# A change to a kernel

A Trainium2 kernel in Tile. Each change is traced through the code before it is run; then its result is given, and at the end why.

## The reference

~~~python
import numpy as np
def setup_inputs():
    batch, seq, d_model, r = 16, 512, 768, 16
    return {
        "x": np.random.randn(batch, seq, d_model).astype(np.float32),
        "A": np.random.randn(d_model, r).astype(np.float32) * 0.1,
        "B": np.random.randn(r, d_model).astype(np.float32) * 0.1,
        "scale": 0.5,
    }
def reference(x: np.ndarray, A: np.ndarray, B: np.ndarray, scale: float) -> np.ndarray:
    lora = np.matmul(np.matmul(x, A), B)
    return (x + scale * lora).astype(np.float32)
import numpy as _np_drawn
_drawn = setup_inputs
def setup_inputs():
    _np_drawn.random.seed(5108608)
    return _drawn()
~~~

## The kernel

This version passes the check below.

~~~python
from contextlib import ExitStack
import concourse.bass as bass
import concourse.tile as tile
from concourse import bass_utils, mybir
from concourse.bass import ds, ts
from concourse._compat import with_exitstack
MM_DT = mybir.dt.float16
PARTS = [8, 8, 16, 16, 16]
GROUP = 8
SUB = 4
APART = 4
SETS, SET = 3, 4
@with_exitstack
def kernel_body(
    ctx: ExitStack,
    tc: tile.TileContext,
    x: bass.AP,
    A: bass.AP,
    B: bass.AP,
    scale: bass.AP,
    out: bass.AP,
):
    nc = tc.nc
    fp32 = mybir.dt.float32
    P = 128
    Q = 32
    NQ = P // Q
    x2 = x.flatten_outer_dims()
    out2 = out.flatten_outer_dims()
    T, D = x2.shape
    R = A.shape[1]
    NC = D // 64
    NG = sum(PARTS) // GROUP
    PAIRS = GROUP // 2
    assert sum(PARTS) * P == T and NG * GROUP == sum(PARTS)
    sc = float(scale)
    def sb(name, shape, dtype):
        return nc.alloc_sbuf_tensor(name, shape, dtype).ap()
    def ps(name, shape):
        return nc.alloc_psum_tensor(name, shape, fp32).ap()
    ROOM = sum(PARTS[:-1])
    x_all = sb("x_sb", [P, ROOM, D], fp32)
    a_rows = sb("a_rows", [P, 64 * R], fp32)
    a_t = sb("a_t", [P, 2, R, Q], fp32)
    w_one = sb("w_one", [Q, NC, 2, R], MM_DT)
    b_rows = sb("b_rows", [P, D], fp32)
    b_half = sb("b_half", [P, D], MM_DT)
    pick = sb("pick", [P, NQ, Q], MM_DT)
    w_bd = sb("w_bd", [P, NC, 2, P], MM_DT)
    b_mm = sb("b_mm", [P, D], MM_DT)
    xn = sb("xn", [P, GROUP, D], MM_DT)
    xt = sb("xt", [P, GROUP, D], MM_DT)
    y_bd = sb("y_bd", [P, GROUP, P], MM_DT)
    lora = [ps(f"lora_ps{i}", [P, 2, D]) for i in range(2)]
    y_ps = ps("ps_yt", [P, GROUP, Q])
    sems = []
    def sem(name):
        sems.append(nc.alloc_semaphore(name))
        return sems[-1]
    parts = []
    where = []
    tok = 0
    for i, S in enumerate(PARTS):
        parts.append(tok)
        where += [(i, s) for s in range(S)]
        tok += S * P
    def memory(t2, i, s, n):
        S = PARTS[i]
        return t2[ds(parts[i], S * P), :].rearrange("(p s) d -> p s d", s=S)[:, ds(s, n), :]
    def held(i, s, n):
        return tiles(where.index((i, s)), n)
    def tiles(t, n):
        return x_all[:, ds(t % ROOM, n), :]
    LOADS = [
        (0, 0, 2), (0, 2, 6), (1, 0, 8), (2, 0, 8), (2, 8, 8), (3, 0, 16), (4, 0, 8), (4, 8, 8)
    ]
    s_load = [sem(f"s_load{k}") for k in range(len(LOADS))]
    def load_of(t):
        i, s = where[t]
        return next(k for k, ld in enumerate(LOADS) if ld[0] == i and ld[1] <= s < ld[1] + ld[2])
    assert SETS * SET == NC
    s_a, s_b = sem("s_a"), sem("s_b")
    s_ready, s_brows, s_pick = sem("s_ready"), sem("s_brows"), sem("s_pick")
    s_w, s_bh, s_bp, s_bm = sem("s_w"), sem("s_bh"), sem("s_bp"), sem("s_bm")
    s_first, s_narrow, s_turned, s_taken = sem("s_first"), sem("s_narrow"), sem("s_turned"), sem("s_taken")
    s_y, s_spread, s_lora = sem("s_y"), sem("s_spread"), sem("s_lora")
    s_free = [sem(f"s_free{p}") for p in range(PAIRS)]
    s_out0, s_out1, s_raise = sem("s_out0"), sem("s_out1"), sem("s_raise")
    s_sum, s_out = tc.alloc_semaphore("s_sum"), tc.alloc_semaphore("s_out")
    MMS = 2 * NC
    STORES = [(0, 0, 8), (1, 0, 8), (2, 0, 16), (3, 0, 16), (4, 0, 16)]
    STORED = [where.index((i, s + n - 1)) // GROUP for i, s, n in STORES]
    section = ExitStack()
    section.enter_context(tc.tile_critical(sync_engine=mybir.EngineType.Pool, no_gpsimd_drain=True))
    def on_sync(e):
        def load(k):
            ld = LOADS[k]
            e.dma_start(out=held(*ld), in_=memory(x2, *ld)).then_inc(s_load[k], 16)
        def summed(k):
            e.wait_ge(s_sum, k + 1)
            if STORED[k] + 1 < NG:
                e.sem_inc(s_free[PAIRS - 1], 1)
        def store(k, done):
            st = STORES[k]
            e.dma_start(out=memory(out2, *st), in_=held(*st)).then_inc(done, 16)
        load(0)
        load(1)
        e.wait_ge(s_ready, 1)
        blocks = A.rearrange("(c e) r -> c (e r)", e=64)
        for c in range(SETS):
            e.dma_start(
                out=a_rows[c : SET * SET : SET, :], in_=blocks[ds(c * SET, SET), :]
            ).then_inc(s_a, 16)
        e.wait_ge(s_brows, 1)
        e.dma_start(out=b_rows[0 : R * APART : APART, :], in_=B).then_inc(s_b, 16)
        for k in range(2, len(LOADS) - 2):
            load(k)
        for p in range(2, PAIRS):
            e.sem_inc(s_free[p], 1)
        summed(0)
        summed(1)
        e.wait_ge(s_lora, 2 * PAIRS + 2)
        store(0, s_out0)
        store(1, s_out1)
        e.wait_ge(s_out0, 16)
        load(len(LOADS) - 2)
        e.wait_ge(s_out1, 16)
        load(len(LOADS) - 1)
        for k in range(2, len(STORES)):
            summed(k)
            if k == 2:
                e.wait_ge(s_raise, 6)
            if k + 1 < len(STORES):
                store(k, s_out)
    here = set()
    def narrowed(e, copy, g, first, n=SUB):
        t = g * GROUP + first
        for k in dict.fromkeys(load_of(t + k) for k in range(n)):
            if (e, k) not in here:
                here.add((e, k))
                e.wait_ge(s_load[k], 16)
        if g:
            e.wait_ge(s_taken, g)
        ins = copy(out=xn[:, ds(first, n), :], in_=tiles(t, n))
        ins.then_inc(s_narrow if g else s_first if first else s_a, 1)
    def on_gpsimd(e):
        e.memset(a_rows[0:Q], 0.0).then_inc(s_ready, 1)
        e.memset(b_rows, 0.0).then_inc(s_brows, 1)
        e.memset(pick, 0.0).then_inc(s_pick, 1)
        e.memset(w_bd.rearrange("p c k m -> p (c k m)").bitcast(fp32), 0.0)
        e.memset(y_bd.rearrange("p s m -> p (s m)").bitcast(fp32), 0.0).then_inc(s_ready, 1)
        e.wait_ge(s_pick, 1)
        e.affine_select(
            out=pick, in_=pick, compare_op=mybir.AluOpType.not_equal, fill=1.0, base=0,
            pattern=[[0, NQ], [-APART, Q]], channel_multiplier=1,
        ).then_inc(s_pick, 1)
        narrowed(e, e.tensor_copy, 0, 0, SUB // 2)
        e.wait_ge(s_pick, 2)
        e.wait_ge(s_b, 16)
        e.tensor_copy(out=b_half, in_=b_rows).then_inc(s_bh, 1)
        e.wait_ge(s_ready, 3)
        e.tensor_copy(
            out=w_one.rearrange("i (c e) k r -> i c e (k r)", c=SETS),
            in_=a_t[0:Q].rearrange("i k r (e c) -> i c e (k r)", c=SET)[:, 0:SETS, 0:SET, :],
        ).then_inc(s_w, 1)
        e.wait_ge(s_w, 1)
        for b in range(NQ):
            e.tensor_copy(
                out=w_bd[ds(b * Q, Q), :, :, ds(b * Q, R)], in_=w_one
            ).then_inc(s_w, 1)
            e.wait_ge(s_w, b + 2)
        for g in range(1, NG):
            narrowed(e, e.tensor_copy, g, SUB)
    def on_scalar(e):
        narrowed(e, e.copy, 0, SUB // 2, SUB // 2)
        narrowed(e, e.copy, 0, SUB)
        e.wait_ge(s_bp, 1)
        e.copy(out=b_mm, in_=lora[0][:, 0, :]).then_inc(s_bm, 1)
        for g in range(NG):
            if g + 1 < NG:
                narrowed(e, e.copy, g + 1, 0)
            e.wait_ge(s_y, g + 1)
            for b in range(NQ):
                q = ds(b * Q, Q)
                last = e.mul(out=y_bd[q, :, q], in_=y_ps[q, :, :], mul=sc)
            last.then_inc(s_spread, 1)
    def on_vector(e):
        e.wait_ge(s_a, SETS * 16 + 1)
        e.transpose(
            out=a_t[0:Q].rearrange("i k r c -> i (k r) c"),
            in_=a_rows[0:Q].rearrange("c (i k r) -> c (k r) i", k=2, r=R),
        ).then_inc(s_ready, 1)
        def turned(first, n):
            ts = [v[:, ds(first, n), :].bitcast(fp32) for v in (xt, xn)]
            return e.transpose(out=ts[0], in_=ts[1])
        def summed(g, p):
            xs = tiles(g * GROUP + 2 * p, 2)
            e.wait_ge(s_lora, g * PAIRS + p + 1)
            ins = e.tensor_tensor(out=xs, in0=xs, in1=lora[p % 2], op=mybir.AluOpType.add)
            if p + 1 == PAIRS and g in STORED:
                ins.then_inc(s_sum, 1)
            elif g + 1 < NG or p + 2 < PAIRS:
                ins.then_inc(s_free[p], 1)
        for h in range(2):
            e.wait_ge(s_first, h + 1)
            ins = turned(h * SUB, SUB)
        ins.then_inc(s_turned, 1)
        for g in range(NG):
            if g + 1 < NG:
                e.wait_ge(s_y, g + 1)
                e.wait_ge(s_narrow, 2 * (g + 1))
                turned(0, GROUP).then_inc(s_turned, 1)
            for p in range(PAIRS):
                summed(g, p)
    def on_tensor(e):
        xv = xt.rearrange("p s (c j k) -> p s c j k", c=NC, k=2)
        def projected(first, last):
            for m in range(first, last):
                c, k = divmod(m, 2)
                mm = e.matmul(
                    y_ps, w_bd[:, c, k, :], xv[:, :, c, :, k],
                    start=(m == 0), stop=(m == MMS - 1),
                )
                if m == 0:
                    mm.then_inc(s_turned, -1)
                if m == 1:
                    mm.then_inc(s_taken, 1)
                if m == MMS - 1:
                    mm.then_inc(s_y, 1)
        def raised(p):
            if p == 0:
                e.wait_ge(s_spread, 1)
            free = s_free[(p + 2) % PAIRS]
            e.wait_ge(free, 1)
            t = lora[p % 2]
            mms = []
            for k in range(2):
                for n0, w in ((0, 512), (512, 256)) if k == 0 else ((0, 256), (256, 512)):
                    mms.append(e.matmul(
                        t[:, k, ds(n0, w)], y_bd[:, 2 * p + k, :], b_mm[:, ds(n0, w)],
                        start=True, stop=True,
                    ))
            if p == 0:
                mms[0].then_inc(s_raise, 1)
                mms[2].then_inc(s_spread, -1)
            mms[1].then_inc(free, -1)
            mms[-1].then_inc(s_lora, 1)
        e.wait_ge(s_pick, 2)
        e.wait_ge(s_bh, 1)
        for n0, w in ((0, 512), (512, 256)):
            last = e.matmul(
                lora[0][:, 0, ds(n0, w)], pick.rearrange("p b r -> p (b r)"),
                b_half[:, ds(n0, w)], start=True, stop=True,
            )
        last.then_inc(s_bp, 1)
        e.wait_ge(s_w, 1 + NQ)
        e.wait_ge(s_turned, 1)
        projected(0, MMS)
        e.wait_ge(s_bm, 1)
        with e.Fori(0, NG - 1):
            raised(0)
            raised(1)
            e.wait_ge(s_turned, 1)
            projected(0, MMS // 2)
            raised(2)
            raised(3)
            projected(MMS // 2, MMS)
        for p in range(PAIRS):
            raised(p)
    on_sync(nc.sync)
    on_gpsimd(nc.gpsimd)
    on_scalar(nc.scalar)
    on_vector(nc.vector)
    on_tensor(nc.tensor)
    nums = [s.num for s in sems]
    assert nums == list(range(nums[0], nums[0] + len(nums)))
    nc.scalar.wait_ge(s_out, (len(STORES) - 3) * 16)
    nc.gpsimd.wait_ge(s_sum, len(STORED))
    nc.gpsimd.sem_clear(range(nums[0], nums[-1] + 1))
    section.close()
    nc.sync.dma_start(out=memory(out2, *STORES[-1]), in_=held(*STORES[-1]))
_INS = ['x', 'A', 'B', 'scale']
_OUTS = [((16, 512, 768), 'float32')]
_NUMBERS = {'scale': 0.5}
def kernel(**inputs):
    import numpy as _np
    import concourse.bacc as _bacc
    import concourse.tile as _tile
    from concourse import mybir as _mybir
    from concourse.bass_utils import run_bass_kernel_spmd as _run
    nc = _bacc.Bacc("TRN2", target_bir_lowering=False, num_devices=1)
    arrays, args = {}, []
    for name in _INS:
        if name in _NUMBERS:
            args.append(_NUMBERS[name])
            continue
        a = _np.ascontiguousarray(inputs[name])
        if a.dtype.kind in "iu":
            a = a.astype(_np.int64)
        arrays[f"in_{name}_dram"] = a
        args.append(nc.dram_tensor(f"in_{name}_dram", a.shape, _mybir.dt.from_np(a.dtype), kind="ExternalInput").ap())
    for i, (shape, dtype) in enumerate(_OUTS):
        dt = _mybir.dt.from_np(_np.dtype(dtype))
        args.append(nc.dram_tensor(f"out_{i}_dram", shape, dt, kind="ExternalOutput").ap())
    with _tile.TileContext(nc) as tc:
        kernel_body(tc, *args)
    r = _run(nc, [arrays], core_ids=[0])
    got = tuple(r.results[0][f"out_{i}_dram"] for i in range(len(_OUTS)))
    return got[0]
~~~

## The check

Each version is built for the chip and then run in the instruction-level simulator with its race detector on. The run must end, and the outputs must be finite and agree with the reference within bounds. A version can fail by a data race, a semaphore race, a deadlock, NaN or inf, wrong values, a read of memory that it has not written, or a refusal by the build. The simulator fills memory that was never written with NaN and refuses most reads of bytes that still belong to an earlier tile. Tile gives a tile its slot at its first write; tiles of one tag take their slots in the order in which the code first writes them, while other ready work may be reordered; a deadlock over slots is found when the kernel is built.

## Change 1, to the kernel above

~~~diff
--- before.py
+++ after.py
@@ -39,6 +39,8 @@
     def ps(name, shape):
         return nc.alloc_psum_tensor(name, shape, fp32).ap()
     ROOM = sum(PARTS[:-1])
+    with nc.sbuf_tensor("x_first", [P, 2, D], fp32) as first:
+        x_first = first.ap()
     x_all = sb("x_sb", [P, ROOM, D], fp32)
     a_rows = sb("a_rows", [P, 64 * R], fp32)
     a_t = sb("a_t", [P, 2, R, Q], fp32)
@@ -90,6 +92,8 @@
     MMS = 2 * NC
     STORES = [(0, 0, 8), (1, 0, 8), (2, 0, 16), (3, 0, 16), (4, 0, 16)]
     STORED = [where.index((i, s + n - 1)) // GROUP for i, s, n in STORES]
+    first = nc.sync.dma_start(out=x_first, in_=memory(x2, *LOADS[0])).then_inc(s_load[0], 16)
+    tc.no_tile_sem_insts.add(first.ins.name)
     section = ExitStack()
     section.enter_context(tc.tile_critical(sync_engine=mybir.EngineType.Pool, no_gpsimd_drain=True))
     def on_sync(e):
@@ -103,7 +107,6 @@
         def store(k, done):
             st = STORES[k]
             e.dma_start(out=memory(out2, *st), in_=held(*st)).then_inc(done, 16)
-        load(0)
         load(1)
         e.wait_ge(s_ready, 1)
         blocks = A.rearrange("(c e) r -> c (e r)", e=64)
@@ -274,7 +277,6 @@
     on_tensor(nc.tensor)
     nums = [s.num for s in sems]
     assert nums == list(range(nums[0], nums[0] + len(nums)))
-    nc.scalar.wait_ge(s_out, (len(STORES) - 3) * 16)
     nc.gpsimd.wait_ge(s_sum, len(STORED))
     nc.gpsimd.sem_clear(range(nums[0], nums[-1] + 1))
     section.close()
~~~

### Trace

1. The hunks in order.
   - Hunk 1 opens `nc.sbuf_tensor("x_first", [P, 2, D], fp32)`, keeps its AP and closes it before `x_all` is allocated.
   - Hunk 2 issues load 0 into `x_first` on the sync queue, with +16 on `s_load[0]`, ahead of the critical section, and puts that instruction in `tc.no_tile_sem_insts`.
   - Hunk 3 drops `load(0)` from `on_sync`.
   - Hunk 4 drops `nc.scalar.wait_ge(s_out, (len(STORES) - 3) * 16)`, a wait for 32.

2. Who writes the bytes that group 0 reads? `held(0, 0, 2)` is `x_all[:, 0:2, :]`, and the load now names `x_first`. The context manager frees its tensor on exit, and the next allocation is `x_all`. `x_first` takes 2*768*4 = 6144 bytes per partition, and `x_all` takes 48*768*4 = 147456. With the freed start address reused, `x_first` covers exactly slots 0 and 1, since [2, D] is contiguous in both. The placement relies on the freed range being handed out at once; nothing is allocated between. Total space does not grow.

3. Is the read ordered after the load? For t = 0, n = 2, `load_of(0)` and `load_of(1)` give k = 0, so gpsimd runs `e.wait_ge(s_load[0], 16)` before its copy. Scalar's first call has t = 2, n = 2, which is k = 1. Its second has t = 4, also k = 1. Only gpsimd reads slots 0 and 1 early, and it waits for the full 16, which means all data has landed.

4. Can the vector add on slots 0 and 1 overtake the load? `summed(0, 0)` waits `s_lora` >= 1. That follows `raised(0)`, which follows `s_spread`, `s_y`, and the projection after `s_turned`. The transposes wait `s_first` and `s_a` = 49. The 49 is 3*16 from the A loads plus 1 from `narrowed(g=0, first=0)` on gpsimd, because the increment expression picks `s_a` there. That copy stands behind `s_load[0]`. Store 0 and the reload of slots 0..7 come later still, the reload behind `s_out0` = 16. The data order closes.

5. Does the early DMA upset `s_load[0]` itself? It has one incrementer, one wait at 16, and a clear by gpsimd after that wait on the same engine. `no_tile_sem_insts` leaves the hand-written increment as the only one. The DMA is traced before the section and has no input from it, so no cycle arises. The name `first` is rebound, but the nested functions take `first` as a parameter, so nothing captures the wrong object. Sync's next instructions, `load(1)` and `e.wait_ge(s_ready, 1)`, do not depend on load 0.

6. Which increments lose their wait in hunk 4? In `on_sync`, k = 2 and k = 3 run `store(k, s_out)`, each +16, total 32. For k = 4, `k + 1 < len(STORES)` is false, so the last store is issued after `section.close()` without `s_out`. The removed line was the only wait on `s_out`.

7. Does something else stand behind those two stores? `nc.gpsimd.wait_ge(s_sum, len(STORED))` waits for 5 sums, which are vector increments and say nothing of stores. The final store sits on the same sync queue and reads tiles 64..79 (slots 16..31). Store 3 is part 3, tiles 32..47, and store 2 tiles 16..31; no shared bytes force an order. The Trainium skill's page "DMA: Bandwidth & Descriptors" says completion is not FIFO per issuing engine.

8. Does the loose increment meet anything? `s_out` comes from `tc.alloc_semaphore`, not from `sem(...)`, so it is outside `sem_clear(range(nums[0], nums[-1] + 1))`. Its release belongs to the context's tail, a drain and barrier. `s_sum` still has its final wait on gpsimd before that tail. `s_out` had its wait on scalar, which would hold scalar at the barrier until both stores landed; now no engine waits on `s_out`. If the tail clears its own semaphores, that clear may be unordered with the 32 increments. The tail's code is not printed, so this is inferred from the split between the two kinds of semaphore.

9. Would values suffer? Stores 2 and 3 write disjoint DRAM rows, and no later instruction overwrites their slots: the reloads hit slots 0..15, store 2 reads 16..31, store 3 reads 32..47. The vector sums for part 4 go to slots 16..31 only if tiles 64..79 exist there; 64 % 48 = 16.

10. Correction to steps 7 and 9: `sum(PARTS)` is 64, so part 4 is tiles 48..63, slots 0..15. Loads 6 and 7 refill those, and the last store reads them. Slots 16..47 are never rewritten, so the outputs stay right.

11. Weighing: the alias and early load close on `e.wait_ge(s_load[k], 16)`. The open place is `s_out`, incremented by two DMAs with no wait before the end of the kernel. The forecast is a semaphore race between those increments and the tail's clear. A pass remains possible if the tail does not touch `s_out` or orders the sync DMAs.

Verdict before the run: it fails with a semaphore race (chance of passing: 30 in 100).

### Result

The version read memory that it had not written, or went out of bounds.

~~~text
RuntimeError: Attempt to read data for sbuf tensor x_sb (id: 7) accessed memory that's potentially conflicting with
  - x_first (line 42, id: 6)
~~~

## Trying a fix

The simulator refuses a read made through `x_sb` (id 7) because the bytes belong to `x_first` (id 6), the tensor of line 42. Hunk 1 frees `x_first` before `x_all` is allocated, so its 2*768*4 = 6144 bytes per partition become slots 0 and 1 of `x_all`. Hunk 2 then writes load 0 under the name `x_first`. The first reader of those slots is likely gpsimd's `narrowed(e, e.tensor_copy, 0, 0, SUB // 2)`, which reads them as `tiles(0, 2)`, hence through `x_sb`. Its wait for 16 on `s_load[0]` orders the bytes but does not change their owner. The line that sets it off is `out=x_first`. The repair has to write and read one tensor. Naming `held(*LOADS[0])` does that for `narrowed` and `summed` alike, whereas a second live tensor would need both readers changed.

~~~diff
--- before.py
+++ after.py
@@ -40,6 +40,4 @@
         return nc.alloc_psum_tensor(name, shape, fp32).ap()
     ROOM = sum(PARTS[:-1])
-    with nc.sbuf_tensor("x_first", [P, 2, D], fp32) as first:
-        x_first = first.ap()
     x_all = sb("x_sb", [P, ROOM, D], fp32)
     a_rows = sb("a_rows", [P, 64 * R], fp32)
@@ -93,5 +91,5 @@
     STORES = [(0, 0, 8), (1, 0, 8), (2, 0, 16), (3, 0, 16), (4, 0, 16)]
     STORED = [where.index((i, s + n - 1)) // GROUP for i, s, n in STORES]
-    first = nc.sync.dma_start(out=x_first, in_=memory(x2, *LOADS[0])).then_inc(s_load[0], 16)
+    first = nc.sync.dma_start(out=held(*LOADS[0]), in_=memory(x2, *LOADS[0])).then_inc(s_load[0], 16)
     tc.no_tile_sem_insts.add(first.ins.name)
     section = ExitStack()
~~~

Load 0 now writes slots 0 and 1 as `x_sb`, so the ownership conflict disappears and the space total stays as it was. The early DMA and the section now share a tensor, so Tile may add a dependency on an instruction listed in `tc.no_tile_sem_insts`, which could be refused or never be met. The 32 increments on `s_out` also remain without a wait and may race at the end. These two open risks make a pass a little less likely than not. Chance of passing: 42 in 100.

The patched version was refused by the build.

~~~text
AssertionError: I-399: dep I-55 has no proc
  line 305, in kernel: with _tile.TileContext(nc) as tc:
~~~

### A second try, on top of the first

The ownership message is gone, so the first cause held; its patch exposed the dependency that the alias had hidden. Line 305 only names the Tile context. I-399 depends on I-55, which has no proc. I-55 is likely the early load and I-399 the critical section or the final store, since both touch `x_all`. The load writes `x_all` in Tile's sight, while `tc.no_tile_sem_insts.add(first.ins.name)` denies it a Tile semaphore to wait on. The load must be an ordinary Tile DMA, ordered before the section by Tile; its increment of `s_load[0]` and gpsimd's wait on it then go. Separately, hunk 4 leaves stores 2 and 3 with 2*16 = 32 increments of `s_out` and no wait on it; that wait returns as well.

~~~diff
--- before.py
+++ after.py
@@ -91,6 +91,5 @@
     STORES = [(0, 0, 8), (1, 0, 8), (2, 0, 16), (3, 0, 16), (4, 0, 16)]
     STORED = [where.index((i, s + n - 1)) // GROUP for i, s, n in STORES]
-    first = nc.sync.dma_start(out=held(*LOADS[0]), in_=memory(x2, *LOADS[0])).then_inc(s_load[0], 16)
-    tc.no_tile_sem_insts.add(first.ins.name)
+    nc.sync.dma_start(out=held(*LOADS[0]), in_=memory(x2, *LOADS[0]))
     section = ExitStack()
     section.enter_context(tc.tile_critical(sync_engine=mybir.EngineType.Pool, no_gpsimd_drain=True))
@@ -138,5 +137,5 @@
         t = g * GROUP + first
         for k in dict.fromkeys(load_of(t + k) for k in range(n)):
-            if (e, k) not in here:
+            if k and (e, k) not in here:
                 here.add((e, k))
                 e.wait_ge(s_load[k], 16)
@@ -276,4 +275,5 @@
     nums = [s.num for s in sems]
     assert nums == list(range(nums[0], nums[0] + len(nums)))
+    nc.scalar.wait_ge(s_out, (len(STORES) - 3) * 16)
     nc.gpsimd.wait_ge(s_sum, len(STORED))
     nc.gpsimd.sem_clear(range(nums[0], nums[-1] + 1))
~~~

The load now has a Tile semaphore, so the dependency can be met, and Pool, the section's sync engine, should wait for it before gpsimd copies slots 0 and 1. `s_load[0]` stays at 0, which no remaining wait needs, and its clear is harmless. The wait for 32 closes `s_out` as in the passing kernel. The remaining risk is that Tile orders only the final store, not the section, behind the load; that seems unlikely. Chance of passing: 77 in 100.

The patched version passed the check.

The run confirms that one name for load 0 and a Tile semaphore satisfy the build and the race detector; the patched version was not run on a chip. "must be an ordinary Tile DMA" is too strong: `load(0)` inside the section passes in the first kernel. "The ownership message is gone, so the first cause held" did not follow: the first try was refused by the build, before the simulator could make that read. Only the last run, which gets past it, bears the first cause out. I-55 and I-399 were guessed. The section likely waits for the whole load, more order than `s_load[0]` gave. The restored `s_out` wait was never tested alone.

## Why change 1 failed

The rule comes from the check: most reads of bytes that still belong to an earlier tile are refused, though a wait orders them. Before the change `load(0)` wrote `held(*ld)`, so writer and readers shared `x_all`.

The second fault has its own rule, taken from the build's refusal: an instruction on which Tile finds a dependency that asks for a wait needs a proc. Before the change load 0 stood inside the critical section, ordered by its own semaphore. That `tc.no_tile_sem_insts` took the proc away is likely, since the patched version, without that line and without the load's `.then_inc`, was built.

For the first read, only the checker likely objects. If both tensors start at one address, the bytes are right, and `e.wait_ge(s_load[k], 16)` holds gpsimd until all of them have landed, as the Trainium skill's page "DMA: Bandwidth & Descriptors" says of the full 16. In that case naming `held(*LOADS[0])` changes no byte that is written and only satisfies the check. The addresses are not printed. Not run on a chip.

The trace in hindsight. Step 2 stopped short. It found that `x_first` covers slots 0 and 1 of `x_all`, then asked only whether the addresses match; step 11 then wrongly closed the place on `e.wait_ge(s_load[k], 16)`. The order that step 3 gives holds. A wait settles order, not ownership. The check printed with the kernel gives the rule, and `out=x_first` against `tiles(t, n)` shows a write and a read under two names.

Step 5 looked at `tc.no_tile_sem_insts` only for its effect on `s_load[0]`. It did not ask whether Tile would need to order later work behind that load, which the first try met once the load wrote `x_all`.

Step 7 gave part 4 as tiles 64..79 and step 9 built on it; step 10 corrected both to tiles 48..63, slots 0..15. Its "never rewritten" for slots 16..47 holds only once stores 2 and 3 are issued: before that, the vector adds rewrite those slots in place. The counts of 49 on `s_a` and 32 on `s_out` hold.

The forecast semaphore race on `s_out` rested on a clear in an unprinted tail. The failing run stopped at the read, the first try stopped at the build, and the patched version has the wait again, so no run tests its removal.

To carry over. When a change writes data through a freed tensor that overlaps a later one, check that the later tensor's reads find a write under its own name; a semaphore wait that orders the accesses does not satisfy this simulator. Once the names agree, check that Tile can order later work behind the load.
